# A change to a kernel

A Trainium2 kernel in Tile. Each change is traced through the code before it is run; then its result is given, and at the end why.

## The inputs

From the reference program:

~~~python
D_MODEL = 1024
BATCH = 1
SEQ = 2048
DEPTH = 2
N_MIXERS = 2
N_A = (DEPTH + 1) // 2
N_B = DEPTH // 2
WIDTH = 3 * D_MODEL // 2
LRU_HEADS = 12
LRU_BLOCK = WIDTH // LRU_HEADS
CONV_A = 4
CONV_B = 3
LRU_C = 8.0
NORM_EPS = 1e-6
kernel_name = "hybrid_rglru_shortconv_trunk"
_drawn_inputs = setup_inputs
def setup_inputs(seed: int = 0) -> dict:
    key = jax.random.key(seed)
    ks = jax.random.split(key, 16)
    f32 = jnp.float32
    x = jax.random.normal(ks[0], (BATCH, SEQ, D_MODEL), f32)
    norm_g = 1.0 + 0.02 * jax.random.normal(ks[1], (DEPTH, D_MODEL), f32)
    a_w_in = jax.random.normal(ks[2], (N_A, D_MODEL, 2 * WIDTH), f32) * D_MODEL ** -0.5
    a_conv_w = jax.random.normal(ks[3], (N_A, CONV_A, WIDTH), f32) * CONV_A ** -0.5
    a_conv_b = 0.02 * jax.random.normal(ks[4], (N_A, WIDTH), f32)
    a_gate_w = jax.random.normal(ks[5], (N_A, LRU_HEADS, LRU_BLOCK, 2 * LRU_BLOCK), f32) * LRU_BLOCK ** -0.5
    a_gate_b = 0.02 * jax.random.normal(ks[6], (N_A, LRU_HEADS, 2 * LRU_BLOCK), f32)
    a0 = jax.random.uniform(ks[7], (N_A, WIDTH), f32, minval=0.9, maxval=0.999)
    a_lambda = jnp.log(a0) - jnp.log1p(-a0)
    a_w_out = jax.random.normal(ks[8], (N_A, WIDTH, D_MODEL), f32) * WIDTH ** -0.5
    b_w_in = jax.random.normal(ks[9], (N_B, D_MODEL, 4 * WIDTH), f32) * D_MODEL ** -0.5
    b_conv_w = jax.random.normal(ks[10], (N_B, CONV_B, WIDTH), f32) * CONV_B ** -0.5
    b_w_out = jax.random.normal(ks[11], (N_B, WIDTH, D_MODEL), f32) * WIDTH ** -0.5
    final_g = 1.0 + 0.02 * jax.random.normal(ks[12], (D_MODEL,), f32)
    return {"x": x, "norm_g": norm_g, "a_w_in": a_w_in, "a_conv_w": a_conv_w,
            "a_conv_b": a_conv_b, "a_gate_w": a_gate_w, "a_gate_b": a_gate_b,
            "a_lambda": a_lambda, "a_w_out": a_w_out, "b_w_in": b_w_in,
            "b_conv_w": b_conv_w, "b_w_out": b_w_out, "final_g": final_g}
def setup_inputs(seed=0):
    import zlib
    import numpy as np
    out = dict(_drawn_inputs(seed))
    spreads = {}
    factors = {'a_gate_b': 8.0, 'final_g': 2.887}
    for name, (base, spread) in spreads.items():
        noise = np.random.default_rng([zlib.crc32(name.encode()), seed]).standard_normal(out[name].shape)
        drawn = base * np.exp(spread * noise) if base else spread * noise
        out[name] = __import__('jax').numpy.asarray(drawn.astype(out[name].dtype))
    for name, factor in factors.items():
        out[name] = (out[name] * factor).astype(out[name].dtype)
    return out
~~~

## The kernel

This version passes the check below. Parts that the changes do not touch are left out, as marked.

~~~python
from contextlib import ExitStack
import concourse.bass as bass
import concourse.tile as tile
from concourse import mybir
from concourse._compat import with_exitstack
F32 = mybir.dt.float32
F16 = mybir.dt.float16
I32 = mybir.dt.int32
AF = mybir.ActivationFunctionType
ALU = mybir.AluOpType
AX = mybir.AxisListType
P = 128
D = 1024
# ... lines 14 to 16 left out
CH = 512
HALF = 1024
KB = D // P
# ... lines 20 to 35 left out
def trunk(ctx, tc, xT, xn, prm, wa, ga, oa, wb, ob, out):
# ... lines 37 to 39 left out
    opp = ctx.enter_context(tc.tile_pool(name="opp", bufs=1))
    wp = ctx.enter_context(tc.tile_pool(name="wp", bufs=1))
    wk = ctx.enter_context(tc.tile_pool(name="wk", bufs=1))
    ps = ctx.enter_context(tc.tile_pool(name="ps", bufs=1, space=bass.MemoryType.PSUM))
# ... lines 44 to 48 left out
        for half in range(2)
# ... lines 50 to 69 left out
    ROW = CH + 8
    def buf(pool, tag, name, bufs, dt=F32):
        return pool.tile([P, ROW], dt, tag=tag, name=name, bufs=bufs)[:, 0:CH]
# ... lines 73 to 77 left out
    def two_over(dst, src):
        v.tensor_scalar(
            out=dst.bitcast(I32), in0=src.bitcast(I32), scalar1=EXP_MASK, scalar2=None,
            op0=ALU.bitwise_xor,
        )
    def wrt(name):
        return buf(wp, "wr", name, 4)
# ... lines 85 to 91 left out
    def gains():
        t = [keep(4) for l in range(2)]
        for l in range(2):
            s.activation(
                keep(KB), col((PC_G0, PC_G1)[l], KB), AF.Square, accum_out=t[l][:, 0:1]
            )
            pt = ps.tile([P, 1], F32, tag="g", name="pt", bufs=2)
            nc.tensor.matmul(pt, ones, t[l][:, 0:1], start=True, stop=True)
            root(t[l][:, 1:2], pt)
            two_over(t[l][:, 2:3], t[l][:, 1:2])
            v.tensor_scalar(
                out=t[l][:, 3:4], in0=t[l][:, 1:2], scalar1=ROOT / H_TOP / W_TOP, scalar2=None,
                op0=ALU.mult,
            )
            gl = keep(KB)
            v.tensor_scalar(
                out=gl, in0=col((PC_G0, PC_G1)[l], KB), scalar1=t[l][:, 2:3],
                scalar2=0.5 * H_TOP / ROOT, op0=ALU.mult, op1=ALU.mult,
            )
            gs.append(gl)
            hs.append(t[l][:, 3:4])
    NSC = 4
    scs, nsc = [[keep(4) for i in range(2)] for n in range(NSC)], [0]
    zsqh = [keep(2 * NH) for half in range(2)]
    zsq = [zsqh[c // 2][:, c % 2 * NH : (c % 2 + 1) * NH] for c in range(4)]
    ab, e, z1, z2 = zsq
    splus, pos, neg = (keep(NH) for i in range(3))
    gbh = keep(2 * NH)
    stA = keep(NH)
    wsq, wsc = keep(2 * NH), [keep(2) for l in range(2)]
    zsc = [keep(3) for c in range(4)]
# ... lines 123 to 128 stand in the diff
    gates = [t[:, i * 2 * P : (i + 1) * 2 * P] for t in gts for i in range(2)]
    def constants():
        s.activation(ab, col(PC_LAM, NH), AF.Abs)
        s.activation(e, ab, AF.Exp, scale=-1.0)
        v.tensor_scalar(out=z1, in0=e, scalar1=2.0, scalar2=None, op0=ALU.add)
        v.reciprocal(z2, z1)
        v.tensor_tensor(out=z1, in0=e, in1=z2, op=ALU.mult)
        v.tensor_tensor(out=z2, in0=z1, in1=z1, op=ALU.mult)
        v.memset(splus, 1.0 / 19.0)
        for n in (17, 15, 13, 11, 9, 7, 5, 3, 1):
            v.tensor_tensor(out=splus, in0=splus, in1=z2, op=ALU.mult)
            v.tensor_scalar(out=splus, in0=splus, scalar1=1.0 / n, scalar2=None, op0=ALU.add)
        v.tensor_tensor(out=splus, in0=splus, in1=z1, op=ALU.mult)
        v.tensor_scalar(
            out=z1, in0=col(PC_LAM, NH), scalar1=-1.0, scalar2=0.0, op0=ALU.mult, op1=ALU.max
        )
        v.scalar_tensor_tensor(
            out=splus, in0=splus, scalar=2.0, in1=z1, op0=ALU.mult, op1=ALU.add
        )
        v.tensor_scalar(out=pos, in0=splus, scalar1=4.0, scalar2=None, op0=ALU.mult)
        v.tensor_scalar(out=neg, in0=splus, scalar1=-4.0, scalar2=None, op0=ALU.mult)
        v.tensor_scalar(
            out=gbh, in0=col(PC_GBR, 2 * NH), scalar1=0.5, scalar2=None, op0=ALU.mult
        )
        v.memset(stA, 0.0)
    NE, NSG, NOP = 9, 8, 58
    def et(name, dt=F32):
        return buf(wk, "e", name, NE, dt)
    def xct(name):
        return wk.tile([P, ROW], F32, tag="xc", name=name, bufs=10)[:, 0 : 3 + CH]
    def halos(t, half, n):
        for c in range(2):
            for m in range(2):
                if half + c == 0:
                    g.memset(t[m, 0, 0][:, 0:n], 0.0)
                else:
                    b = t[m, half, 0] if c else t[m, 0, 1]
                    g.tensor_copy(t[m, half, c][:, 0:n], b[:, CH : CH + n])
    def xt(name, dt=F32):
        return buf(opp, "x", name, 36, dt)
    def sgt(name):
        return buf(wk, "sg", name, NSG)
    def op32(name, dt=F32):
        return buf(opp, "op", name, NOP, dt)
    squared = [None]
    def add_square(acc, x, first, eng):
        if first:
            return s.activation(acc, x, AF.Square)
        sq = et("sq")[:, 0 : x.shape[1]]
        ins = s.activation(sq, x, AF.Square)
        squared[0] = eng.tensor_tensor(out=acc, in0=acc, in1=sq, op=ALU.add)
        return ins
    def sums_of(acc, ss, behind=None):
        for i in range(acc.shape[1] // P):
            ins = nc.tensor.matmul(
                ss[:, i : i + 1], acc[:, i * P : (i + 1) * P], ones[:, 0:1],
                start=True, stop=True,
            )
# ... lines 187 to 193 stand in the diff
        v.reciprocal(r, r)
        if queue:
            rd = dr.tile([CH], F32, tag="rd", name="rd", bufs=2)
            queue.dma_start(rd.rearrange("(i p) -> p i", p=P), r)
            queue.dma_start(inv, rd.partition_broadcast(P))
            return
        pn = ps.tile([P, CH], F32, tag="g", name="pn", bufs=2)[:, 0 : n * P]
# ... lines 201 to 207 stand in the diff
            if behind is not None:
                after(ins, behind)
        copy(inv, pn)
        return ins
    PR = 10000
    def inv_of(acc, inv, queue=None, copy=s.copy):
        ss = ps.tile([P, 4], F32, tag="g", name="ss", bufs=2)[:, 0 : acc.shape[1] // P]
        with tc.high_priority(PR):
            return sums_of(acc, ss), inv_from(ss, inv, queue, copy)
    def inv_between(acc, inv, queue=None):
        ss = ps.tile([P, 4], F32, tag="g", name="ss", bufs=2)[:, 0 : acc.shape[1] // P]
        with tc.high_priority(PR):
            sums_of(acc, ss, pe_last[0])
        if not queue:
            yield
        with tc.high_priority(PR):
            inv_from(ss, inv, queue, s.copy, pe_last[0])
        yield
    def normed(l, x, kk, inv):
        return v.scalar_tensor_tensor(
            out=x, in0=x, scalar=gs[l][:, kk : kk + 1], in1=inv, op0=ALU.mult, op1=ALU.mult
        )
    def add(ops, name, k, src):
        t = pair16(opp, "op", "op", NOP)
# ... lines 232 to 247 stand in the diff
                ins = normed(l, x[kk, c], kk, inv[c])
                if evac_last[0] is not None:
                    after(ins, evac_last[0])
        def block(name, k, kk, c):
            if (name, k) not in ops:
                norm(kk, c)
                add(ops, name, k, x[kk, c])
        t1, t2 = {}, {}
# ... lines 256 to 258 left out
        for k in ks:
# ... lines 260 to 262 left out
            add(ops, "T1", k, t1[k])
        yield
        for k in ks:
# ... lines 266 to 268 left out
            add(ops, "T2", k, t2[k])
# ... lines 270 to 284 left out
    def unit_squares(raw, order=range(4), behind=()):
        nsc[0] += 1
        sq, sw = scs[nsc[0] % NSC]
        for i, m in enumerate(order):
            junk = buf(wp, "ws", "junk", 2)
            ins = s.activation(junk, raw[m], AF.Square, accum_out=sq[:, m : m + 1])
            if behind:
                after(ins, behind[i])
        return sq, sw
    def unit_scale(l, sq, sw, behind=None):
        pt = ps.tile([P, 4], F32, tag="g", name="pt", bufs=2)
        ins = nc.tensor.matmul(pt, ones, sq, start=True, stop=True)
        if behind is not None:
            after(ins, behind)
        v.tensor_reduce(out=sw[:, 0:1], in_=pt, axis=AX.X, op=ALU.add)
        root(sw[:, 1:2], sw[:, 0:1])
        two_over(sw[:, 2:3], sw[:, 1:2])
        v.tensor_scalar(
            out=sw[:, 2:3], in0=sw[:, 2:3], scalar1=0.5 * W_TOP / ROOT, scalar2=None, op0=ALU.mult
        )
        v.tensor_scalar(
            out=sw[:, 3:4], in0=sw[:, 1:2], scalar1=hs[l], scalar2=ROOT,
            op0=ALU.mult, op1=ALU.mult,
        )
        return sw
    def load_weights(wdram, ordered=False, behind=None):
        raw = [wrt("wr") for n in range(4)]
        for n in range(4):
            ld = sp.dma_start(raw[n], wdram[:, n * CH : (n + 1) * CH])
            if ordered:
                in_order(ld)
# ... lines 316 to 342 stand in the diff
                sp.dma_start(raw[n], wdram[:, n * CH : (n + 1) * CH])
            for k in range(4):
                kk = slice(k * P, (k + 1) * P)
                for n in (kh, 2 + kh):
                    v.tensor_scalar(
                        out=gained[n][:, kk], in0=raw[n][:, kk],
                        scalar1=col(PC_G0 + 4 * kh + k), scalar2=None, op0=ALU.mult,
                    )
            yield
        sums = unit_squares(raw, (0, 2, 1, 3), w["squares"])
        yield
        sw = unit_scale(0, *sums, w["behind"])
        w["undo"] = sw[:, 3:4]
        yield
        for n in (0, 2, 1, 3):
            w[("A11", "A12", "A21", "A22")[n]] = split(raw[n], sw)
        yield
    def unit_weights(l, wdram, w, sw=None, behind=None, plain=False, ordered=True):
        raw = load_weights(wdram, ordered and sw is not None, behind)
        if sw is None:
            sums = unit_squares(raw)
            yield
            sw = unit_scale(l, *sums, pe_last[0])
        w["undo"] = sw[:, 3:4]
        w["scale"] = sw
        yield
        if plain:
            for name, n in (("A11", 0), ("A21", 2), ("A12", 1), ("A22", 3)):
                w[name] = split(raw[n], sw)
                yield
            return
        for name, a in combinations(raw):
            w[name] = split(a, sw)
            yield
    def combinations(raw):
        def wsum(x, y, op):
            t = buf(wp, "ws", "ws", 2)
            g.tensor_tensor(out=t, in0=x, in1=y, op=op)
            return t
        a11, a12, a21, a22 = raw
        yield "A11", a11
        s1 = wsum(a21, a22, ALU.add)
# ... lines 385 to 387 left out
        yield "A12", a12
        yield "S4", wsum(a12, s2, ALU.subtract)
        yield "S3", wsum(a11, a21, ALU.subtract)
        yield "A22", a22
    def mm3(acc, wh, wl, xh, xl, start, stop, behind=None):
        kw = dict(skip_group_check=True)
        ins = nc.tensor.matmul(acc, wh, xh, start=start, stop=False, **kw)
        if behind is not None:
# ... lines 396 to 401 stand in the diff
            after(ins, throttle[0])
    def acc_tile(name):
        return ps.tile([P, CH], F32, tag="acc", name=name, bufs=6)
    pending = []
    def flush():
        while pending:
            pending.pop(0)()
    def unit(w, ops, dest, done, end):
        undo = w["undo"]
        def product(acc, wn, xn, start, stop):
            for k in range(4):
                kk = slice(k * P, (k + 1) * P)
                t, x = w[wn], ops[xn, k]
                pe_last[0] = mm3(
                    acc, t[:, 0, kk], t[:, 1, kk], x[:, 0, :], x[:, 1, :],
                    start and k == 0, stop and k == 3,
                )
        def taken(m, c, acc):
            with tc.high_priority(1000):
                marked["ACT"] = s.activation(d[m, c], acc, AF.Copy, scale=undo)
        def plus(m, c, acc):
            with tc.high_priority(1000):
                ins = v.scalar_tensor_tensor(
                    out=d[m, c], in0=acc, scalar=undo, in1=d[m, c], op0=ALU.mult, op1=ALU.add
# ... lines 426 to 446 left out
        q = acc_tile("q")
        product(q, "A12", "B21", True, True)
# ... lines 449 to 456 left out
        def last():
            product(p, "A22", "T4", False, True)
# ... lines 459 to 461 left out
            end()
        pending.append(last)
    def unit_of_blocks(w, ops, dest, done, end, chunks=range(2), evict=None, pin=False):
        for c in chunks:
            accs = [acc_tile("acc") for m in range(2)]
            for kh in range(2):
                for k in range(4):
                    for m in range(2):
                        kk = slice(k * P, (k + 1) * P)
# ... lines 471 to 477 stand in the diff
                if kh == 0:
                    flush()
                    yield
            for m in range(2):
                if evict:
                    evict(m, c, accs[m], w["undo"])
                    continue
                d = dest(m, c)
                s.activation(d, accs[m], AF.Copy, scale=w["undo"])
# ... lines 487 to 512 stand in the diff
        deferred.append([steps, fn])
    def tick(n=1):
        for d in list(deferred):
            d[0] -= n
            if d[0] <= 0:
                deferred.remove(d)
                d[1]()
    extra = []
    def advance(side):
# ... lines 522 to 528 stand in the diff
    def in_proj(l, units, ops, first, side):
        none = iter(())
        SCALE = [0] * 4 + [1] + [0] * 4
        def take(n, half, w, prep, blocks, chunks=range(2), end=None, pace=None):
            _, dest, done, before, after, *evict = units[n]
            before(half)
            pace = list(pace or ())
            args = ()
            if blocks:
                take_out = evict and (lambda m, c, a, undo: evict[0](m, half, c, a, undo))
                args = chunks, take_out, n > 1
            for _ in (unit_of_blocks if blocks else unit)(
                w, ops[half], lambda m, c: dest(m, half, c), lambda m, c, t: done(m, half, c, t),
                lambda: end(half) if end else after(half), *args
            ):
                for _ in range(pace.pop(0) if pace else 1 + blocks):
                    next(prep, None)
                for _ in range(1 + blocks):
                    advance(side)
            if prep is not none and not pace:
                run(prep)
# ... lines 550 to 558 stand in the diff
            w = {}
            prep = iter(())
            if n < len(units):
                prep = unit_weights(
                    l, units[n][0], w, sw, behind=behind, plain=plain(n), ordered=False
                )
            next(prep, None)
            return w, prep
        blocks = l == 0
        w0, (w1, prep) = first
        def last_two(n, w):
            w1, prep = ahead(n + 1)
            take(n, 0, w, prep, False, pace=[0, 0, 0, 0, 1, 2, 2])
            take(n + 1, 0, w1, prep, False)
            w, prep = ahead(n, sw=w["scale"])
            take(n + 1, 1, w1, prep, False, pace=[2, 1, 1, 1, 1, 1, 1])
            take(n, 1, w, prep, False)
        if blocks:
            start_blocks(w0, w1)
            wn, prep = ahead(2, blocks_last[0])
            take(1, 1, w1, none, True)
            take(0, 1, w0, prep, True)
        else:
            take(0, 0, w0, prep, False)
            w0, prep = ahead(0)
            take(1, 0, w1, prep, False, pace=SCALE)
            take(1, 1, w1, prep, False)
            wn, prep = ahead(2)
            take(0, 1, w0, prep, False, pace=[0, 0, 1, 1, 2, 2])
        for n in range(2, len(units)):
# ... lines 589 to 592 left out
            wn, prep = ahead(n + 1)
# ... lines 594 to 596 left out
    def nothing(*_):
# ... lines 598 to 618 left out
    def z_square(z, kp, m, half, c, steps=SQUARED):
        def square():
            sq = zsq[2 * half + c]
# ... lines 622 to 626 left out
    def scale_from(sq, t, behind=None):
        pt = ps.tile([P, 2 * NH], F32, tag="g", name="pt", bufs=2)[:, 0 : sq.shape[1]]
        ins = nc.tensor.matmul(pt, ones, sq, start=True, stop=True)
# ... lines 630 to 641 left out
    def now(ins, eng=None):
# ... lines 643 to 645 left out
    def out_scale(wdram, t):
        sq = wsq
# ... lines 648 to 652 left out
        scale_from(sq, t, pe_last[0] or blocks_last[0])
# ... lines 654 to 656 left out
    def in_A(ops, first, head, side, before_end, beside):
        units, heads0 = [], []
# ... lines 659 to 661 left out
        def pair(hp):
            heads = (2 * hp, 2 * hp + 1)
            us, tails, sg, gw, taps, gu = {}, {}, {}, {}, [], []
            zs = {}, {}
            last = hp == NH // 2 - 1
            def conv(m, half, c, a, undo=None):
                h = heads[m]
                us[m, half, c] = u = buf(wk, "u", "u", 14)
                if undo is not None and not taps:
                    taps.append(tapt[hp % 2])
                    v.tensor_scalar(
                        out=taps[0], in0=col(PC_AW + 8 * hp, 8), scalar1=undo, scalar2=None,
                        op0=ALU.mult,
                    )
                def wc(k):
                    return col(PC_AW + 4 * h + k)
                def ac(k):
# ... lines 679 to 685 stand in the diff
                    for n in range(1, 4):
                        v.scalar_tensor_tensor(
                            out=u[:, n:], in0=a[:, 0 : CH - n], scalar=ac(3 - n), in1=u[:, n:],
                            op0=ALU.mult, op1=ALU.add,
                        )
                    v.tensor_scalar(
                        out=tail[:, 0:3], in0=a[:, CH - 3 : CH],
                        scalar1=1.0 if undo is None else undo, scalar2=None, op0=ALU.mult,
                    )
                    for n in range(1, 4) if before is not None else ():
                        v.scalar_tensor_tensor(
                            out=u[:, 0:n], in0=before[:, 3 - n : 3], scalar=wc(3 - n),
                            in1=u[:, 0:n], op0=ALU.mult, op1=ALU.add,
                        )
            gated, scanned = set(), set()
            def gate(m, half, c):
                if (m, half, c) in gated and (m, half, c) in scanned:
# ... lines 703 to 706 left out
                    z_done(
                        "A", hp, m, half, c, z, zs[half],
# ... lines 709 to 713 left out
            def mixer(half, c):
# ... lines 715 to 748 left out
                for m, (h, a, w, u) in enumerate(kept):
                    marked["POOL"] = g.tensor_tensor(out=u, in0=w, in1=u, op=ALU.mult)
                    v.tensor_tensor_scan(
                        out=u, data0=a, data1=u, initial=stA[:, h : h + 1],
                        op0=ALU.mult, op1=ALU.add,
                    )
                    v.tensor_copy(stA[:, h : h + 1], u[:, CH - 1 : CH])
                    scanned.add((m, half, c))
                    gate(m, half, c)
                yield
            def xdest(m, half, c):
                if not heads0:
                    heads0.extend(head())
                conv(m, half, c, heads0[m][:, 3 : 3 + CH])
            def xafter(half):
                side.extend([mixer(half, 0), mixer(half, 1)])
            def silu(m, half, c, a, undo):
                if not gu:
                    gu.append(gut[hp % 2])
                    v.tensor_scalar(
                        out=gu[0], in0=undo, scalar1=0.5, scalar2=None, op0=ALU.mult
                    )
                    gu.append(undo)
                sg[m, half, c] = t = buf(wk, "sz", "sg", 10)
                with tc.high_priority(1000):
                    s.activation(t, a, AF.Tanh, scale=gu[0])
                    v.scalar_tensor_tensor(
                        out=t, in0=t, scalar=1.0, in1=a, op0=ALU.add, op1=ALU.mult
# ... lines 777 to 784 stand in the diff
    def in_B(ops, first, side, before_end, beside):
        units = []
        def pair(jp):
            js = (2 * jp, 2 * jp + 1)
            cg, pb = {}, {}
            def cdest(m, half, c):
                cg[m, half, c] = sgt("cg")
                return cg[m, half, c]
            def pdest(m, half, c):
                pb[m, half, c] = xct("pb")
                return pb[m, half, c][:, 2 : 2 + CH]
# ... lines 796 to 799 left out
            def times(m, half, c):
                t = pb[m, half, c][:, 2 : 2 + CH]
# ... lines 802 to 856 left out
                z_done("B", jp, m, half, c, z, zs[half], tiles, steps)
# ... lines 858 to 872 left out
    def after(ins, first):
        tc.add_manual_dep(
            ins.ins, first.ins.name,
            mybir.DependencyInfo(mybir.DependencyClass.NoSync, mybir.DependencyReason.SCHED_ONLY),
            reason="order",
        )
# ... lines 879 to 882 left out
        if eng in last_of:
# ... lines 884 to 886 left out
    def out_scales(sq, t, wsc, behind=None):
# ... lines 888 to 909 left out
    NZS = 30
    class OutSums:
# ... lines 912 to 950 left out
        def split_w(self, pool, tag, bufs, a, eng=None):
# ... lines 952 to 958 left out
        def weights(self, pre):
            yield from pre
            for k in range(KH):
                raw = []
                for n in range(4):
                    raw.append(buf(wk, "wx", "wx", 4))
                    sp.dma_start(raw[n], self.raw_w(k, n))
                yield
                for name, a in self.sums_only(raw) if self.l == "A" else combinations(raw):
                    if name:
                        sp.dma_start(wt[self.l, name, k], self.split_w(wk, "wy", 2, a, "ACT"))
                    yield
# ... lines 971 to 996 left out
        def load_x(self, half, dest, q):
            m, c = dest
            t = self.x[half, m, c, q] = xt("xo")
            return sp.dma_start(t, xsrc(self.l, ND * m + q, 2 * half + c))
# ... lines 1001 to 1004 left out
        def split(self):
            _, make, *what = self.splits.pop(0)
            make(*what)
        def split_z(self, half, name, k):
            raw = self.raw.pop((half, name, k))
            pool, tag, bufs = (opp, "op", NOP) if self.l == "B" else (opp, "zs", NZS)
# ... lines 1011 to 1025 left out
        def run(self, emit, end_chunk, beside=nothing, ending=iter(())):
# ... lines 1027 to 1031 left out
            def product(acc, half, name, q, ts):
                start = SEVEN[name][2]
                for k in range(KH):
                    w, x = self.wops[name, k], self.zops[half, name, k]
                    kk = slice(q * P, (q + 1) * P)
                    behind = None if ts is CHUNK else last_of.get("PE")
                    mm = mm3(
# ... lines 1039 to 1044 left out
            def add_to_x(acc, half, name, q, ts, final):
                m, c = SEVEN[name][1]
                x = self.x[half, m, c, q]
                ins = v.scalar_tensor_tensor(
# ... lines 1049 to 1057 left out
            for half, order in enumerate(self.ORDERS):
                accs = {}
# ... lines 1060 to 1062 left out
                for p, (name, ts) in enumerate(steps):
# ... lines 1064 to 1069 left out
                    for q in range(ND):
                        self.fetch_to(n)
                        while self.splits and self.splits[0][0] <= n:
                            self.split()
                        if SEVEN[name][2]:
                            accs[chain, q] = acc_tile("acc")
                        a = accs[chain, q]
# ... lines 1077 to 1081 left out
                        beside(n)
                        tick(1 if ts is CHUNK else 0.5)
                        n += 1 if ts is CHUNK else 0.5
                    if ts is not CHUNK:
                        lag(0)
                lag(0)
    def xsrc(l, d, c):
        rows = slice(d * P, (d + 1) * P)
        if l == "A":
            return xT[rows, c * CH : (c + 1) * CH]
        return x2[c][rows, :]
    def load(l, k, c, t):
        ins = sp.dma_start(t, xsrc(l, k, c))
        if l == "B":
            in_order(ins)
        return t
    def run(gen):
        for _ in gen:
# ... lines 1100 to 1111 stand in the diff
        for i in range(4):
            t = wk.tile([P, D], F32, tag="xn", name="xn", bufs=4)
# ... lines 1114 to 1183 stand in the diff
        o = OutSums(l, wdram, t)
        def start(anchor):
            o.start(anchor)
            extra.append([0, 1, o.ahead()])
        return o, start
    def rest_of_extra():
# ... lines 1190 to 1196 stand in the diff
    rest_of_extra()
    hB, inv, sums, w0 = [{}, {}], {}, {}, {}
    early, sws = [], []
    xh, ended = [{}, {}], {}
    def emitA(c, d, x, ts, ins):
        sp.dma_start(x2[c][d * P : (d + 1) * P, :], x)
        xh[c // 2][d, c % 2] = x
        n = ended[c] = ended.get(c, 0) + 1
        if n == 1:
            sums[c] = et("sa")
            if c // 2 not in inv:
                inv[c // 2] = [xt("inv") for i in range(2)]
        add_square(sums[c], x, n == 1, v if (c, n) == (3, KB) else g)
        return n == KB
    def endA(c, ts):
        if c == 3:
            return
        steps = inv_between(sums[c], inv[c // 2][c % 2])
        for n in (3, 5) if c else (2, 4):
            defer(lambda: next(steps, None), n)
    def besideA(n):
        if n in (1, 5):
            raw = []
            u = n // 4
            for q in range(4):
                raw.append(buf(wk, "wx", "wx", 4))
                in_order(sp.dma_start(raw[q], wb[u][:, q * CH : (q + 1) * CH]))
            sws.append(unit_scale(1, *unit_squares(raw), pe_last[0]))
        if n >= 32 and n < 36:
            k = n - 32
            for kk, name in ((k, "B11"), (k + 4, "B21")):
                normed(1, xh[0][kk, 0], kk, inv[0][0])
                add(hB[0], name, k, xh[0][kk, 0])
        if n == 35:
            for ks in ((0, 1), (2, 3)):
                early.append(build_h(1, xh[0], inv[0], ks, hB[0], (0,)))
            early.append(unit_weights(1, wb[0], w0, sws[0]))
        if n >= 53:
            for kk in range(3 * n - 159, min(KB, 3 * n - 156)):
                normed(1, xh[1][kk, 0], kk, inv[1][0])
        while early and next(early[0], "end") == "end":
            early.pop(0)
    outA.run(emitA, endA, besideA)
    x = xh[1]
    while early:
        run(early.pop(0))
    w0 = w0, ahead(1, wb[1], sws[1])
    acc3 = sums[3]
    def second_half():
        h = build_h(1, x, inv[1], range(4), hB[1], (0,))
        steps = inv_between(acc3, inv[1][1])
        next(steps)
        next(h)
        for k in range(4):
            add(hB[1], "B21", k, x[k + 4, 0])
        yield
        next(steps)
        yield
        yield from h
# ... lines 1256 to 1262 stand in the diff
    def emitB(c, d, x, ts, ins):
        kept[c, d] = x
        f = x[:, ts]
        gain = col(PC_GF + d)
        if c not in sums:
            sums[c] = et("sa")
        n = count[c, ts.start, ts.stop] = count.get((c, ts.start, ts.stop), 0) + 1
        if ts is CHUNK:
            add_square(sums[c], f, n == 1, g)
            s.activation(f, f, AF.Copy, scale=gain)
            return n == KB
        turn("DVE", ins)
        acc = sums[c][:, ts]
        sq = acc if n == 1 else et("sq")[:, 0 : f.shape[1]]
        turn("ACT", s.activation(sq, f, AF.Square))
        if n == KB:
            squares[ts.start] = sq
        elif n > 1:
            turn("DVE", v.tensor_tensor(out=acc, in0=acc, in1=sq, op=ALU.add))
        if d in POOLED:
            turn("ACT", s.activation(f, f, AF.Copy, scale=gain))
        return n == KB
    def endB(c, ts):
        if ts is not CHUNK:
            defer(lambda: endings.append(last_chunk(c, ts)), 1 if ts is FIRST else 0)
            return
        iv = et("inv")
        def ended():
            yield from inv_between(sums[c], iv, g if c < 2 else None)
            for d in range(KB):
                f = kept[c, d]
                eng = g if d % 3 == 2 else v
# ... lines 1295 to 1300 left out
    def last_chunk(c, ts):
# ... lines 1302 to 1305 left out
        ss = ps.tile([P, 4], F32, tag="g", name="ss", bufs=2)[:, 0 : len(tiles)]
# ... lines 1307 to 1333 left out
        def times_inv(d):
# ... lines 1335 to 1338 left out
            else:
                ins = v.scalar_tensor_tensor(
# ... lines 1341 to 1361 left out
    outB.run(emitB, endB, ending=ending)
# ... lines 1363 to 1426 left out
~~~

## The check

Each version is built for the chip and then run in the instruction-level simulator with its race detector on. The run must end, and the outputs must be finite and agree with the reference within bounds. A version can fail by a data race, a semaphore race, a deadlock, NaN or inf, wrong values, a read of memory that it has not written, or a refusal by the build. The simulator fills memory that was never written with NaN and refuses most reads of bytes that still belong to an earlier tile. Tile gives a tile its slot at its first write; tiles of one tag take their slots in the order in which the code first writes them, while other ready work may be reordered; a deadlock over slots is found when the kernel is built.

## Change 1, to the kernel above

~~~diff
--- before.py
+++ after.py
@@ -123,6 +123,7 @@
     gts = [buf(cst, f"gts{m}", f"gts{m}", 1) for m in range(2)]
     zjunk = keep(CH)
     rows = [keep(4) for c in range(2)]
+    unscale = rows[0]
     tapt, gut = ([keep(n) for i in range(2)] for n in (8, 1))
     tailt = [[[keep(3) for c in range(4)] for m in range(2)] for i in range(2)]
     ws2 = keep(2 * CH).rearrange("p (m c) -> p m c", m=2)
@@ -187,7 +188,7 @@
             if behind is not None:
                 after(ins, behind)
         return ins
-    def inv_from(ss, inv, queue, copy, behind=None):
+    def inv_from(ss, inv, queue, copy, behind=None, eng=v):
         n = inv.shape[1] // P
         r = cst.tile([P, 4], F32, tag="r", name="r", bufs=2)[:, 0:n]
         s.activation(r, ss, AF.Sqrt, bias=epst[:, 0:1], scale=1.0 / D)
@@ -201,7 +202,7 @@
         dgs = buf(wk, "dg", "dg", 2)
         for i in range(n):
             dg = dgs[:, i * P : (i + 1) * P]
-            v.tensor_scalar(
+            eng.tensor_scalar(
                 out=dg, in0=col(PC_ID, P), scalar1=r[:, i : i + 1], scalar2=None, op0=ALU.mult
             )
             ins = nc.tensor.matmul(pn[:, i * P : (i + 1) * P], ones, dg, start=True, stop=True)
@@ -232,16 +233,14 @@
         hi = s.activation(t[:, 0, :], src, AF.Copy)
         ops[name, k] = t
         return hi, v.tensor_tensor(out=t[:, 1, :], in0=src, in1=t[:, 0, :], op=ALU.subtract)
-    def build_blocks(l, x, inv, ops):
-        ins = []
-        for c in range(2):
-            for kh in range(2):
-                for k in range(4):
-                    n = normed(l, x[k + 4 * kh, c], k + 4 * kh, inv[c])
-                    if len(ins) > 1:
-                        after(n, ins[-2][1])
-                    ins.append(add(ops, f"B{kh + 1}{c + 1}", k, x[k + 4 * kh, c]))
-                yield ins[-1]
+    built = []
+    def build_blocks(l, x, c, inv, ops):
+        for d in range(KB):
+            n = normed(l, x[d, c], d, inv)
+            if len(built) > 1:
+                after(n, built[-2][1])
+            built.append(add(ops, f"B{d // 4 + 1}{c + 1}", d % 4, x[d, c]))
+            yield built[-1]
     def build_h(l, x, inv, ks, ops, ready=()):
         def norm(kk, c):
             if c not in ready:
@@ -316,27 +315,15 @@
             if behind is not None:
                 after(ld, behind)
         return raw
-    last_hi = [None]
     def split(src, sw):
         t = pair16(wp, "wc", "wc", 8)
-        last_hi[0] = s.activation(t[:, 0, :], src, AF.Copy, scale=sw[:, 2:3])
+        s.activation(t[:, 0, :], src, AF.Copy, scale=sw[:, 2:3])
         v.scalar_tensor_tensor(
             out=t[:, 1, :], in0=src, scalar=sw[:, 2:3], in1=t[:, 0, :],
             op0=ALU.mult, op1=ALU.subtract,
         )
         return t
-    def block_weights(l, wdram, w):
-        raw = load_weights(wdram)
-        yield
-        sums = unit_squares(raw)
-        yield
-        sw = unit_scale(l, *sums, w["behind"])
-        w["undo"] = sw[:, 3:4]
-        for n in (0, 2, 1, 3):
-            w[("A11", "A12", "A21", "A22")[n]] = split(raw[n], sw)
-            yield
-    def first_weights(wdram, w):
-        raw, gained = ([sgt("w0") for n in range(4)] for i in range(2))
+    def first_weights(wdram, w, raw, gained):
         w["raw"] = gained
         for kh in range(2):
             for n in (kh, 2 + kh):
@@ -396,6 +383,7 @@
             after(ins, behind)
         nc.tensor.matmul(acc, wh, xl, start=False, stop=False, **kw)
         return nc.tensor.matmul(acc, wl, xh, start=False, stop=stop, **kw)
+    norm_last = [None]
     throttle, pe_last, blocks_last, evac_last = [None, None], [None], [None], [None]
     def hold(ins):
         if throttle[0] is not None:
@@ -471,7 +459,7 @@
                         t, x = w[f"A{m + 1}{kh + 1}"], ops[f"B{kh + 1}{c + 1}", k]
                         blocks_last[0] = mm3(
                             accs[m], t[:, 0, kk], t[:, 1, kk], x[:, 0, :], x[:, 1, :],
-                            kh + k == 0, kh + k == 4,
+                            kh + k == 0, kh + k == 4, None if k else norm_last[0],
                         )
                         if pin:
                             pe_last[0] = blocks_last[0]
@@ -487,26 +475,41 @@
                 done(m, c, d)
             yield
         end()
-    def first_blocks(w, x):
-        accs = w["accs"] = [acc_tile("acc") for m in range(2)]
+    def first_blocks(ws, x):
+        for w in ws:
+            w["accs"] = [acc_tile("acc") for m in range(2)]
         behind = None
-        for d in range(KB):
+        for u, d in [(u, d) for u in range(2) for d in range(2)] + [
+            (u, d) for d in range(2, KB) for u in range(2)
+        ]:
+            w = ws[u]
             kk = slice((d % 4) * P, (d % 4 + 1) * P)
             for m in range(2):
                 ins = nc.tensor.matmul(
-                    accs[m], w["raw"][2 * m + d // 4][:, kk], x[d, 0],
+                    w["accs"][m], w["raw"][2 * m + d // 4][:, kk], x[d, 0],
                     start=d == 0, stop=d == KB - 1, skip_group_check=True,
                 )
                 if behind is not None:
                     after(ins, behind)
             behind = yield ins
-    def first_done(accs, inv, behind):
-        t = [xct("xb") for m in range(2)]
+    def first_done(ws, inv, behind):
+        t = [xct("xb") for n in range(4)]
+        undo = ws[1]["undo"]
+        two_over(unscale[:, 0:1], undo)
+        v.tensor_scalar(
+            out=unscale[:, 0:1], in0=unscale[:, 0:1], scalar1=0.5, scalar2=None, op0=ALU.mult
+        )
         for m in range(2):
-            after(
-                v.tensor_tensor(out=t[m][:, 3 : 3 + CH], in0=accs[m], in1=inv, op=ALU.mult),
-                behind,
+            ins = v.tensor_tensor(
+                out=t[m][:, 3 : 3 + CH], in0=ws[0]["accs"][m], in1=inv, op=ALU.mult
             )
+            after(ins, behind)
+        for m in range(2):
+            ins = v.scalar_tensor_tensor(
+                out=t[2 + m][:, 3 : 3 + CH], in0=ws[1]["accs"][m], scalar=unscale[:, 0:1],
+                in1=inv, op0=ALU.mult, op1=ALU.mult,
+            )
+            after(ins, behind)
         return t
     deferred = []
     def defer(fn, steps):
@@ -522,7 +525,7 @@
         tick()
         for e in list(extra):
             e[0] += 1
-            if e[0] % e[1] == 0 and next(e[2], "end") == "end":
+            if e[0] > 0 and e[0] % e[1] == 0 and next(e[2], "end") == "end":
                 extra.remove(e)
         while side and next(side[0], "end") == "end":
             side.pop(0)
@@ -550,9 +553,10 @@
         def plain(n):
             return l == 0
         def start_blocks(w0, w1):
-            take(1, 0, w1, iter(()), True, end=nothing)
-            for m in range(2):
-                units[0][1](m, 0, 0)
+            take(1, 0, w1, iter(()), True, (1,), end=nothing)
+            for u in range(2):
+                for m in range(2):
+                    units[u][1](m, 0, 0)
             take(0, 0, w0, iter(()), True, (1,))
             units[1][4](0)
         def ahead(n, behind=None, sw=None):
@@ -679,7 +683,7 @@
                     return wc(k) if undo is None else taps[0][:, 4 * m + k : 4 * m + k + 1]
                 before = tails.get((m, 2 * half + c - 1))
                 tails[m, 2 * half + c] = tail = tailt[hp % 2][m][2 * half + c]
-                with tc.high_priority(1000 if undo is not None else 1):
+                with tc.high_priority(1 if (hp, half, c) < (0, 0, 2) else 1000):
                     ins = s.activation(u, a, AF.Identity, scale=ac(3), bias=col(PC_AB + h))
                     if undo is not None:
                         marked["ACT"] = ins
@@ -777,8 +781,10 @@
                     )
                 gated.add((m, half, c))
                 gate(m, half, c)
+            def gdest(m, half, c):
+                silu(m, half, c, heads0[2 + m][:, 3 : 3 + CH], first[1][0]["undo"])
             units.append((wa[2 * hp], xdest, nothing, beside, xafter, conv))
-            units.append((wa[2 * hp + 1], nothing, nothing, beside, nothing, silu))
+            units.append((wa[2 * hp + 1], gdest, nothing, beside, nothing, silu))
         for hp in range(NH // 2):
             pair(hp)
         in_proj(0, units, ops, first, side)
@@ -1100,12 +1106,13 @@
             pass
     w0, w1, hA = {}, {}, [{}, {}]
     inv0, inv1 = [[xt("inv") for c in range(2)] for half in range(2)]
-    prep0 = first_weights(wa[0], w0)
-    gains()
-    constants()
+    prep0 = first_weights(wa[0], w0, *([sgt("w0") for n in range(4)] for i in range(2)))
+    prep1 = first_weights(
+        wa[1], w1, [wrt("wr") for n in range(4)], [buf(wk, "mx", "w1", 10) for n in range(4)]
+    )
     x0, x1, xrows = {}, {}, {}
-    def load_x(x, c):
-        for d in range(KB):
+    def load_x(x, c, blocks=range(KB)):
+        for d in blocks:
             x[d, c % 2] = load("A", d, c, xt("xs"))
     def load_rows(c):
         xrows[c] = []
@@ -1114,70 +1121,81 @@
             xrows[c].append(t)
             r0 = c * CH + i * P
             sp.dma_start(t, xn[r0 : r0 + P, :])
-    for kh in range(2):
-        next(prep0)
-        for d in range(4 * kh, 4 * kh + 4):
-            x0[d, 0] = load("A", d, 0, xt("xs"))
-    prep = block_weights(0, wa[1], w1)
-    next(prep)
+    next(prep0)
+    gains()
+    load_x(x0, 0, (0, 1))
+    next(prep1)
+    load_x(x0, 0, (2, 3))
+    next(prep0)
+    next(prep1)
+    load_x(x0, 0, range(4, KB))
     load_rows(1)
     load_x(x0, 1)
     for c in (2, 3):
         load_rows(c)
         load_x(x1, c)
-    blocks0 = build_blocks(0, x0, inv0, hA[0])
     acc = et("sa")
     sq = [add_square(acc, x0[d, 0], d == 0, v) for d in range(KB)]
-    w0["squares"] = sq[1], sq[2], sq[3], sq[7]
+    w0["squares"] = sq[1], sq[1], sq[3], sq[3]
+    w1["squares"] = sq[1], sq[3], sq[7], sq[7]
     next(prep0)
-    next(prep)
-    firsts = first_blocks(w0, x0)
-    for d in range(5):
-        mm = next(firsts)
-    w0["behind"] = mm
-    ss = ps.tile([P, 4], F32, tag="g", name="ss", bufs=2)
-    with tc.high_priority(PR):
-        mm = sums_of(acc, ss, mm)
-    next(prep0)
-    mm = w1["behind"] = firsts.send(mm)
-    with tc.high_priority(PR):
-        mm = inv_from(ss, inv0[0], None, v.tensor_copy, mm)
-    run(prep)
-    firsts.send(mm)
-    blocks_last[0] = next(firsts)
-    split0 = [next(blocks0) for i in range(2)]
+    next(prep1)
     def sum_rows(c, behind):
         for i, t in enumerate(xrows[c]):
-            after(
-                s.activation(t, t, AF.Square, accum_out=rows[c % 2][:, i : i + 1]), behind
-            )
-    def inv_of_rows(c, inv):
+            ins = s.activation(t, t, AF.Square, accum_out=rows[c % 2][:, i : i + 1])
+            after(ins, behind[i])
+    def inv_of_rows(c, inv, behind):
         with tc.high_priority(PR):
-            inv_from(rows[c % 2], inv, None, v.tensor_copy, blocks_last[0])
-    sum_rows(1, split0[0][0])
+            return inv_from(rows[c % 2], inv, None, s.copy, behind, g)
+    firsts = first_blocks((w0, w1), x0)
+    mm = None
+    for step in range(2 * KB):
+        mm = firsts.send(mm)
+        if step == 5:
+            w0["behind"] = w1["behind"] = mm
+            ss = ps.tile([P, 4], F32, tag="g", name="ss", bufs=2)
+            with tc.high_priority(PR):
+                mm = sums_of(acc, ss, mm)
+            next(prep1)
+            next(prep0)
+            sum_rows(1, [sq[7]] * 4)
+        elif step == 7:
+            with tc.high_priority(PR):
+                mm = inv_from(ss, inv0[0], None, v.tensor_copy, mm)
+            run(prep1)
+            run(prep0)
+        elif step == 9:
+            mm = inv_of_rows(1, inv0[1], mm)
+        else:
+            mm = None
+    blocks_last[0] = norm_last[0] = mm
+    blocks0 = build_blocks(0, x0, 0, inv0[0], hA[0])
+    for _ in range(3):
+        next(blocks0)
+    chunk1 = list(build_blocks(0, x0, 1, inv0[1], hA[0]))
+    sum_rows(2, [hi for hi, _ in chunk1[0::2]])
     def head():
-        return first_done(w0["accs"], inv0[0], split0[-1][1])
+        return first_done((w0, w1), inv0[0], chunk1[-1][1])
     def second():
-        inv_of_rows(1, inv0[1])
-        split0.extend(blocks0)
-        run(prep0)
-        yield
-        h = build_blocks(0, x1, inv1, hA[1])
-        for c in range(2):
-            sum_rows(2 + c, split0[2 + c][0])
-            for _ in range(4 - 2 * c):
-                yield
-            inv_of_rows(2 + c, inv1[c])
+        h = [build_blocks(0, x1, c, inv1[c], hA[1]) for c in range(2)]
+        norm_last[0] = inv_of_rows(2, inv1[0], blocks_last[0])
+        yield
+        chunk2 = list(h[0])
+        sum_rows(3, [hi for hi, _ in chunk2[0::2]])
+        for _ in range(8):
             yield
-            for _ in range(2):
-                next(h)
-                yield
+        norm_last[0] = inv_of_rows(3, inv1[1], blocks_last[0])
+        yield
+        run(h[1])
+        yield
+        run(blocks0)
+        yield
     def ahead(l, wdram, sw=None):
         w = {}
         prep = unit_weights(l, wdram, w, sw)
         next(prep)
         return w, prep
-    first = w0, (w1, prep)
+    first = w0, (w1, iter(()))
     sideA = [second()]
     preA, preB = out_scale(oa, wsc[0]), out_scale(ob, wsc[1])
     def follows(l, wdram, t):
@@ -1190,7 +1208,7 @@
         while extra:
             run(extra.pop(0)[2])
     outA, startA = follows("A", oa, wsc[0])
-    extra.append([-50, 2, outA.weights(preA)])
+    extra.append([-30, 2, outA.weights(preA)])
     in_A(hA, first, head, sideA, startA, nothing)
     while sideA:
         advance(sideA)
@@ -1256,7 +1274,7 @@
     sideB = [second_half()]
     sums.clear()
     outB, startB = follows("B", ob, wsc[1])
-    extra.append([-24, 3, outB.weights(preB)])
+    extra.append([-48, 3, outB.weights(preB)])
     in_B(hB, w0, sideB, startB, nothing)
     rest_of_extra()
     kept, squares, endings, count = {}, {}, [], {}
~~~

### Trace

1. Hunks in order.
 - `unscale = rows[0]`: alias of a [P,4] slice.
 - `inv_from` gains `eng=v`, used for the `dg` diagonals.
 - `build_blocks` becomes per chunk, with a shared `built` list.
 - `last_hi` and `block_weights` go; `first_weights` takes `raw, gained`.
 - `norm_last` is added and passed as `behind` in `unit_of_blocks`.
 - `first_blocks` covers two units (four `acc` tiles); `first_done` makes four `xc` tiles.
 - `advance` adds `e[0] > 0`.
 - `start_blocks` runs only chunk 1 of unit 1, then both units' dests.
 - `conv` priority changes; `gdest` feeds `silu`.
 - Setup order is rewritten: `wr` holds w1's raw, `mx` its gained weights, and `gains()` and `constants()` leave their place.
 - `head` and `second` are rewritten, and the offsets of `extra` change.

2. Does `unscale` overwrite sums still needed? `rows[c % 2]` puts chunk 2 in `rows[0]`, and `sum_rows(2, ...)` is written before `head()`. `head()` is called from `xdest`, reached by `units[u][1](m, 0, 0)` after `take(1, 0, ..., (1,), end=nothing)`. Inside that take the first yield of `unit_of_blocks` is followed by `advance(side)`, which runs `second` up to its first yield, including `norm_last[0] = inv_of_rows(2, inv1[0], blocks_last[0])`. So the Sqrt that reads `rows[0]` is written before `two_over(unscale[:, 0:1], undo)`, and Tile tracks the write after read. Chunks 1 and 3 use `rows[1]`; chunk 1 is consumed at step 9, before `sum_rows(3)`. The alias holds.

3. Is g legal for `eng.tensor_scalar`? Output `dgs`, input `col(PC_ID, P)` and scalar `r` or a slice of it are SBUF. The Trainium skill's PSUM page bars GpSimd from PSUM only; `pn` is written by TensorE and read by `s.copy`. Legal.

4. PSUM: tag `acc` has 6 slots. `first_blocks` opens 4, chunk 1 of unit 1 takes 2: six in all. `take(0, 0, ..., (1,))` then needs 2 more, freed by the unit 1 evictions through `silu` or by `first_done`. Neither reader waits on those later matmuls: `first_done` stands behind `chunk1[-1][1]`, a VectorE subtract. Each accumulator is a tile of its own, so one group's start flag does not clear another's bank. No cycle appears.

5. The `firsts` loop: 16 steps; the list gives (0,0),(0,1),(1,0),(1,1), then 6 × 2 = 12 pairs, total 16. First `send(None)` is legal on a fresh generator. At step 5 `mm` becomes the last sums matmul, at 7 and 9 the last `inv_from` matmul, and otherwise None. After step 15 `mm` is None, so `blocks_last[0] = norm_last[0] = None`; `mm3` guards `behind is not None`, and `blocks_last` is set by `unit_of_blocks` before `second` first runs. Harmless.

6. `first_weights` yields: kh 0, kh 1, sums, scale, splits. Each of `prep0` and `prep1` gets two load calls, one after `squares` is set, one at step 5 after `behind` is set, then `run`. Keys exist when read. The `sg` tag holds 4 + 4 = 8 = NSG; `wr` holds 4 of 4; `wc` gets 4 + 4 = 8.

7. Do operands exist when `second` is late? Advances: 4 in `take(1,0)`, 4 in `take(0,0)`, then 2 per yield in `take(1,1)`. `chunk2` is built at advance 2, before `take(1,1)`. Eight yields are advances 2 to 9, the norm of chunk 3 is advance 10, `run(h[1])` is advance 11, and chunk 1 of `take(1,1)` starts after advance 12. `run(blocks0)` is at 12, ahead of unit 2. Order closes.

8. `gdest` reads `heads0[2 + m]` after `xdest` filled four tiles, and `first[1][0]["undo"]` is w1's. `two_over` times 0.5 gives 1/undo if undo is a power of two; the constants that decide this are left out.

9. Removed calls. The old lines `gains()` and `constants()` both go. The new lines bring back `gains()` after `next(prep0)`. Do any new lines bring back `constants()`? The added lines in order are `next(prep0)`, `gains()`, `load_x(x0, 0, (0, 1))`, `next(prep1)`, `load_x`, `next(prep0)`, `next(prep1)`, `load_x`, then squares, the `firsts` loop, `build_blocks`, `head`, `second`, `first`. None calls it. Left-out lines are unchanged, and the printed old call is the one that ran in the setup; a second call in unchanged lines is not shown, and it would reset `stA`.

10. Who else writes what `constants()` wrote? It holds `v.memset(stA, 0.0)`, the `splus` series, `pos`, `neg` and `gbh`. For `stA` the only other printed write is `v.tensor_copy(stA[:, h : h + 1], u[:, CH - 1 : CH])`, which follows the scan. The first scan for head 0 takes `initial=stA[:, h : h + 1]`, so column 0 is read before any write. `pos`, `neg` and `gbh` have no other printed writer; their consumers stand in left-out lines, so the finding rests on `stA`.

11. Could an order or a default save it? `keep` hands out a slice of a tile without a printed initial value, and the simulator fills unwritten bytes with NaN. The scan multiplies that initial value into every later element of the head's recurrence. For every head the first chunk meets it, on every schedule.

12. Weighing: aliasing, slot counts, generator steps and ordering close. The dropped `constants()` leaves `stA` unwritten at the first `tensor_tensor_scan`, with `pos`, `neg` and `gbh` also without a printed writer. The forecast is a read of never-written memory.

Verdict before the run: it reads memory that it has not written, or goes out of bounds (chance of passing: 4 in 100).

### Result

The version read memory that it had not written, or went out of bounds.

~~~text
RuntimeError: Attempt to read data for sbuf tensor fixed_310 (id: 6) accessed memory that's uninitialized
~~~

## Trying a fix

Steps 9 to 11 hold: `constants()` lost its only printed call. The message's `fixed_310` is likely the tile of which its kept buffers are slices; the name alone does not single out `stA`. A repair must restore every write, and before `second` traces consumers, hence the call after `gains()`.

~~~diff
--- before.py
+++ after.py
@@ -1124,4 +1124,5 @@
     next(prep0)
     gains()
+    constants()
     load_x(x0, 0, (0, 1))
     next(prep1)
~~~

One call writes `splus`, `pos`, `neg`, `gbh` and `stA` before any mixer is traced, so Tile orders their readers behind it. It adds no tile and takes no PSUM slot. It needs only the parameter columns, as before the change. The main risk is a second fault that the missing data hid, in the new `head`, the late `second` or the `gdest` scaling; the counts traced there close, so a pass is likely. Chance of passing: 87 in 100.

The patched version passed the check.

The run confirms that one `constants()` call after `gains()` cures the fault; on a chip it was not run. It does not confirm that the bytes read in `fixed_310` are `stA`, nor that this place is the only one. The try says `second` traces consumers, but its lines build blocks and norms; the printed reader, `initial=stA[:, h : h + 1]`, stands in `mixer`.

## Why change 1 failed

The rule that decides the case comes from the check's statement: memory that the simulator finds never written may as a rule not be read. Before the change the setup line `constants()`, right after `gains()`, wrote `splus`, `pos`, `neg`, `gbh` and `stA` ahead of any mixer. The change deletes both calls, and its added lines bring back only `gains()`.

By the printed lines `stA` would be read unwritten at the first scan; `gbh`, `pos` or `neg` is likely met earlier, in left-out mixer lines.

A chip's result would be harmed: the engines would take whatever the SBUF held as the recurrence's start and likely as the decay and gate constants, which nothing else printed computes. Not run.

The trace in hindsight. Step 9 decided it, by listing the setup calls and finding none to `constants()`; steps 10 and 11 carried it to the first scan, and these hold. Recounted: `first_blocks` takes 4 + 12 = 16 sends; the `acc` slots are 4 + 2 = 6; `sg` holds 4 + 4 = 8; the eight yields fall on advances 2 to 9, with the chunk 3 norm at 10, `run(h[1])` at 11 and `run(blocks0)` at 12. Step 8 rested on the left-out constants, and step 10 left the consumers of `pos`, `neg` and `gbh` to left-out lines. The failing run and the patched version, which adds that one call alone, together settle the doubt in step 9: no unprinted call supplied the writes before the first read. They also bear out the rest of the change as the check sees it. The trace named no second fault, and none showed.

To carry over. When a change reorders a setup sequence, match every deleted call against the added lines, and for each one not restored list the buffers it alone writes before their first read.
